# A change to a kernel

A Trainium2 kernel in Tile. Each change is traced through the code before it is run; then its result is given, and at the end why.

## The reference

~~~python
import jax, jax.numpy as jnp
from jax import lax
import numpy as np
D_MODEL = 1024
BATCH = 1
SEQ = 512
DEPTH = 1
CHUNK = 64
Q_BLOCK = 128
N_META = 16
SB_HEADS = 8
SB_HEAD_DIM = 64
GLA_HEADS = 4
GLA_HEAD_DK = 128
GLA_HEAD_DV = 256
GATE_RANK = 16
GATE_TAU = 16.0
D_FF = 2816
CONV_W = 3
N_BRANCHES = 2
EPS = 1e-6
SB_WIDTH = SB_HEADS * SB_HEAD_DIM
GLA_K_WIDTH = GLA_HEADS * GLA_HEAD_DK
GLA_V_WIDTH = GLA_HEADS * GLA_HEAD_DV
IN_WIDTHS = (SB_WIDTH, SB_WIDTH, SB_WIDTH, GLA_K_WIDTH, GLA_K_WIDTH, GLA_V_WIDTH, GLA_V_WIDTH, GATE_RANK, N_BRANCHES * D_MODEL)
IN_TOTAL = 3 * SB_WIDTH + 2 * GLA_K_WIDTH + 2 * GLA_V_WIDTH + GATE_RANK + N_BRANCHES * D_MODEL
kernel_name = "hybrid_stickbreak_gla_convffn_block"
def _rmsnorm(x, g):
    xf = x.astype(jnp.float32)
    y = xf * lax.rsqrt(jnp.mean(xf * xf, axis=-1, keepdims=True) + EPS)
    return (y * g.astype(jnp.float32)).astype(x.dtype)
def _split_cols(a, widths):
    outs, start = [], 0
    for w in widths:
        outs.append(a[..., start:start + w])
        start += w
    return outs
def _heads(a, n_heads):
    b, l, _ = a.shape
    return a.reshape(b, l, n_heads, -1).transpose(0, 2, 1, 3)
def _stick_breaking(q, k, v):
    b, h, lp, dh = q.shape
    nb = lp // Q_BLOCK
    scale = dh ** -0.5
    kpos = jnp.arange(lp)
    qb = q.reshape(b, h, nb, Q_BLOCK, dh).transpose(2, 0, 1, 3, 4)
    def block(args):
        qi, i = args
        z = jnp.einsum('bhqd,bhkd->bhqk', qi, k).astype(jnp.float32) * scale
        qpos = i * Q_BLOCK + jnp.arange(Q_BLOCK)
        strict = kpos[None, :] < qpos[:, None]
        u = jnp.where(strict, jax.nn.log_sigmoid(-z), 0.0)
        tail = lax.cumsum(u, axis=3, reverse=True) - u
        w = jnp.where(strict, jnp.exp(jax.nn.log_sigmoid(z) + tail), 0.0)
        return jnp.einsum('bhqk,bhkd->bhqd', w.astype(v.dtype), v)
    out = lax.map(block, (qb, jnp.arange(nb)))
    return out.transpose(1, 2, 0, 3, 4).reshape(b, h, lp, dh)
def _gla(q, k, v, g):
    b, h, lp, dk = q.shape
    dv = v.shape[-1]
    nc = lp // CHUNK
    def to_chunks(a):
        return a.reshape(b, h, nc, CHUNK, a.shape[-1]).transpose(2, 0, 1, 3, 4)
    qc, kc, vc, gc = to_chunks(q), to_chunks(k), to_chunks(v), to_chunks(g)
    causal = jnp.tril(jnp.ones((CHUNK, CHUNK), dtype=bool))
    def step(state, inp):
        qi, ki, vi, gi = inp
        cum = jnp.cumsum(gi, axis=2)
        diff = cum[:, :, :, None, :] - cum[:, :, None, :, :]
        decay = jnp.exp(jnp.where(causal[None, None, :, :, None], diff, -jnp.inf))
        att = jnp.einsum('bhtd,bhsd,bhtsd->bhts', qi, ki, decay)
        o = jnp.einsum('bhts,bhsv->bhtv', att, vi) + jnp.einsum('bhtd,bhdv->bhtv', qi * jnp.exp(cum), state)
        last = cum[:, :, -1:, :]
        state = jnp.exp(last[:, :, 0, :])[..., None] * state + jnp.einsum('bhsd,bhsv->bhdv', ki * jnp.exp(last - cum), vi)
        return state, o
    state0 = jnp.zeros((b, h, dk, dv), jnp.float32)
    _, oc = lax.scan(step, state0, (qc, kc, vc, gc))
    return oc.transpose(1, 2, 0, 3, 4).reshape(b, h, lp, dv)
def _causal_dwconv(a, w, bias):
    a_p = jnp.pad(a, ((0, 0), (CONV_W - 1, 0), (0, 0)))
    y = lax.conv_general_dilated(a_p, w[:, None, :].astype(a.dtype), window_strides=(1,), padding='VALID',
                                 dimension_numbers=('NWC', 'WIO', 'NWC'), feature_group_count=a.shape[-1])
    return y + bias.astype(a.dtype)
def setup_inputs(seed: int = 0) -> dict:
    key = jax.random.key(seed)
    ks = jax.random.split(key, 20)
    f32 = jnp.float32
    def nrm(k, shape, scale):
        return jax.random.normal(k, shape, f32) * scale
    def gain(k, n):
        return 1.0 + 0.02 * jax.random.normal(k, (DEPTH, n), f32)
    return {
        "x": nrm(ks[0], (BATCH, SEQ, D_MODEL), 1.0),
        "meta_tokens": nrm(ks[1], (N_META, D_MODEL), 1.0),
        "norm_mix_pre": gain(ks[2], D_MODEL),
        "w_in": nrm(ks[3], (DEPTH, D_MODEL, IN_TOTAL), D_MODEL ** -0.5),
        "w_gk_up": nrm(ks[4], (DEPTH, GATE_RANK, GLA_K_WIDTH), GATE_RANK ** -0.5),
        "b_gk": nrm(ks[5], (DEPTH, GLA_K_WIDTH), 0.1),
        "gla_head_norm": gain(ks[6], GLA_HEAD_DV),
        "w_sb_out": nrm(ks[7], (DEPTH, SB_WIDTH, D_MODEL), SB_WIDTH ** -0.5),
        "w_gla_out": nrm(ks[8], (DEPTH, GLA_V_WIDTH, D_MODEL), GLA_V_WIDTH ** -0.5),
        "w_o": nrm(ks[9], (DEPTH, D_MODEL, D_MODEL), D_MODEL ** -0.5),
        "norm_mix_post": gain(ks[10], D_MODEL),
        "norm_ffn_pre": gain(ks[11], D_MODEL),
        "w_ffn_up": nrm(ks[12], (DEPTH, D_MODEL, D_FF), D_MODEL ** -0.5),
        "w_ffn_gate": nrm(ks[13], (DEPTH, D_MODEL, D_FF), D_MODEL ** -0.5),
        "conv_w": nrm(ks[14], (DEPTH, CONV_W, D_FF), CONV_W ** -0.5),
        "conv_b": nrm(ks[15], (DEPTH, D_FF), 0.02),
        "w_ffn_down": nrm(ks[16], (DEPTH, D_FF, D_MODEL), D_FF ** -0.5),
        "norm_ffn_post": gain(ks[17], D_MODEL),
    }
def reference(x, meta_tokens, norm_mix_pre, w_in, w_gk_up, b_gk, gla_head_norm, w_sb_out, w_gla_out, w_o,
              norm_mix_post, norm_ffn_pre, w_ffn_up, w_ffn_gate, conv_w, conv_b, w_ffn_down, norm_ffn_post):
    b, s, _ = x.shape
    L = s + N_META
    Lp = -(-L // Q_BLOCK) * Q_BLOCK
    meta = jnp.broadcast_to(meta_tokens[None].astype(x.dtype), (b, N_META, D_MODEL))
    h = jnp.concatenate([meta, x], axis=1)
    for l in range(DEPTH):
        hn = _rmsnorm(h, norm_mix_pre[l])
        hn_p = jnp.pad(hn, ((0, 0), (0, Lp - L), (0, 0)))
        proj = hn_p @ w_in[l]
        sb_q, sb_k, sb_v, g_q, g_k, g_v, g_r, g_lr, merge = _split_cols(proj, IN_WIDTHS)
        sb = _stick_breaking(_heads(sb_q, SB_HEADS), _heads(sb_k, SB_HEADS), _heads(sb_v, SB_HEADS))
        sb = sb.transpose(0, 2, 1, 3).reshape(b, Lp, SB_WIDTH)[:, :L]
        glog = jax.nn.log_sigmoid((g_lr @ w_gk_up[l] + b_gk[l]).astype(jnp.float32)) / GATE_TAU
        gq = _heads(g_q, GLA_HEADS).astype(jnp.float32) * (GLA_HEAD_DK ** -0.5)
        gk = _heads(g_k, GLA_HEADS).astype(jnp.float32)
        gv = _heads(g_v, GLA_HEADS).astype(jnp.float32)
        o = _gla(gq, gk, gv, _heads(glog, GLA_HEADS))
        o = _rmsnorm(o, gla_head_norm[l])
        o = o.transpose(0, 2, 1, 3).reshape(b, Lp, GLA_V_WIDTH)[:, :L].astype(h.dtype)
        o = o * jax.nn.silu(g_r[:, :L])
        gates = jax.nn.sigmoid(merge[:, :L])
        gate_sb, gate_gla = gates[..., :D_MODEL], gates[..., D_MODEL:]
        mix = (gate_sb * (sb @ w_sb_out[l]) + gate_gla * (o @ w_gla_out[l])) @ w_o[l]
        h = h + _rmsnorm(mix, norm_mix_post[l])
        hn = _rmsnorm(h, norm_ffn_pre[l])
        up = hn @ w_ffn_up[l]
        act = jax.nn.gelu(_causal_dwconv(up, conv_w[l], conv_b[l]), approximate=True)
        ffn = (act * (hn @ w_ffn_gate[l])) @ w_ffn_down[l]
        h = h + _rmsnorm(ffn, norm_ffn_post[l])
    return h[:, N_META:]
_drawn_inputs = setup_inputs
def setup_inputs(seed=0):
    import zlib
    import numpy as np
    out = dict(_drawn_inputs(seed))
    spreads = {}
    factors = {'gla_head_norm': 4.892,
     'norm_mix_post': 3.547,
     'norm_ffn_pre': 3.407,
     'conv_b': 4.79,
     'norm_ffn_post': 4.973}
    for name, (base, spread) in spreads.items():
        noise = np.random.default_rng([zlib.crc32(name.encode()), seed]).standard_normal(out[name].shape)
        drawn = base * np.exp(spread * noise) if base else spread * noise
        out[name] = __import__('jax').numpy.asarray(drawn.astype(out[name].dtype))
    for name, factor in factors.items():
        out[name] = (out[name] * factor).astype(out[name].dtype)
    return out
~~~

## The kernel

This version passes the check below. Parts that the changes do not touch are left out, as marked.

~~~python
import math
from contextlib import ExitStack
import concourse.bass as bass
import concourse.tile as tile
from concourse import mybir
from concourse.masks import make_identity
from concourse._compat import with_exitstack
F32 = mybir.dt.float32
F32R = mybir.dt.float32r
I32 = mybir.dt.int32
AF = mybir.ActivationFunctionType
ALU = mybir.AluOpType
PSUM = bass.MemoryType.PSUM
P = 128
D = 1024
KT = D // P
NM = 16
SEQ = 512
T = NM + SEQ
SPLIT = 272
T0 = 14
TQ = T - T0
ALL = ((0, SPLIT), (SPLIT, T))
LATE = ((T0, SPLIT), (SPLIT, T))
OUTS = ((0, SPLIT - T0), (SPLIT - T0, TQ))
FFNS = ((0, 256), (256, TQ))
SBH, SBD = 8, 64
GH, GK, GV = 4, 128, 256
RANK = 16
FF = 2816
FT = FF // P
EPS = 1e-6
SET_LN_EXP = 6
C_SBQ, C_SBK, C_SBV = 0, 512, 1024
C_GQ, C_GK, C_GV, C_GR, C_LR = 1536, 2048, 2560, 3584, 4608
C_MSB, C_MGLA = 4624, 5648
CHUNKS = [(0, 128), (128, 128), (256, 128), (384, 128), (512, 16)]
WARM = 6
EASY = 4
GA = 3
CUT = 12
WIDE, LEVELS = (64, 32), (16, 8, 4, 2, 1)
@with_exitstack
def block_kernel(ctx: ExitStack, tc: tile.TileContext, x, meta_tokens, norm_mix_pre, w_in, w_gk_up, b_gk,
# ... lines 45 to 53 left out
    psm = ctx.enter_context(tc.tile_pool(name="psm", bufs=2, space=PSUM))
    pss = ctx.enter_context(tc.tile_pool(name="pss", bufs=2, space=PSUM))
    cst = ctx.enter_context(tc.tile_pool(name="cst", bufs=1))
    wp = ctx.enter_context(tc.tile_pool(name="wp", bufs=3))
    def mmt(name):
        return psm.tile([P, 1024], F32, tag="mm", name=name)
    def pst(name, tag="s"):
        return pss.tile([P, 512], F32, tag=tag, name=name)
    def f32(ap):
        return ap.bitcast(F32)
    def load_w(src, nk, name, hi_out=None, lo_out=None, lo_eng=pool, into=None):
        ncol = src.shape[-1]
        raw = wp.tile([P, nk, ncol], F32, tag="raw", name=f"raw_{name}")
        sp.dma_start(raw, src)
        if hi_out is None:
            hi_out = (into or wp).tile([P, nk, ncol], F32R, tag="wh", name=f"wh_{name}", bufs=2)
            lo_out = (into or wp).tile([P, nk, ncol], F32R, tag="wl", name=f"wl_{name}", bufs=2)
        act.copy(hi_out, raw)
        lo_eng.tensor_tensor(out=lo_out, in0=raw, in1=f32(hi_out), op=ALU.subtract)
        return hi_out, lo_out
    def cols(w, c0, n=P):
        return w[:, c0 : c0 + n].rearrange("(k p) m -> p k m", p=P)
    def wrows(w, k0, nk, c0, c1):
        return w[k0 * P : (k0 + nk) * P, c0:c1].rearrange("(k p) m -> p k m", p=P)
    def proj(w, xh, xl, segs, name, apart=False):
        wh, wl = w
        nk, m = wh.shape[1], wh.shape[2]
        (l0, l1), (_, l2) = segs
        pt = mmt(f"pt_{name}")
        segs = [(pt[:m, 512 - l1 + l0 : 512], l0, l1), (pt[:m, 512 : 512 + l2 - l1], l1, l2)]
        steps = [(k, a, b) for k in range(nk) for a, b in ((wh, xh), (wh, xl), (wl, xh))]
        for grp in ([[s] for s in segs] if apart else [segs]):
            for n, (k, a, b) in enumerate(steps):
                for dst, lo, hi in grp:
                    pe.matmul(dst, a[:, k, :], b[:, k, lo:hi], start=n == 0, stop=n == len(steps) - 1)
        return pt[:m, 512 - l1 + l0 : 512 + l2 - l1]
    last_exp = [None]
    def rstd_of(pl, ss, n, name, between=None):
        shp = list(ss.shape)
        r0 = pl.tile(shp, F32, tag=f"rs_r{shp[1]}", name=f"r0_{name}")
        act.activation(r0, ss, AF.Ln, scale=1.0 / n, bias=epst[: shp[0]])
        last_exp[0] = act.activation(r0, r0, AF.Exp, scale=-0.5)
        v = pl.tile(shp, F32, tag=f"rs_v{shp[1]}", name=f"v_{name}")
# ... lines 97 to 99 left out
        a = pl.tile(shp, F32, tag=f"rs_a{shp[1]}", name=f"a_{name}")
# ... lines 101 to 106 left out
        return a
    def split(hi, lo, src):
        act.copy(hi, src)
        dve.tensor_tensor(out=lo, in0=src, in1=f32(hi), op=ALU.subtract)
    def split_v(hi, lo, src):
        dve.tensor_copy(hi, src)
        dve.tensor_tensor(out=lo, in0=src, in1=f32(hi), op=ALU.subtract)
    def tables(n):
        return act.add_instruction(mybir.InstLoadActFuncSet(
            act_func_set_id=n, name=nc.get_next_instruction_name(), engine=mybir.EngineType.Activation, ins=[], outs=[]))
    def sigmoid(pl, x, m, nm, bufs=1, tag="lse", out=None):
        e = pl.tile(list(x.shape), F32, tag=tag, name=f"lse{nm}", bufs=bufs)
# ... lines 119 to 130 left out
    epst = cst.tile([P, 1], F32, name="epst")
    dve.memset(epst, EPS)
    tables(SET_LN_EXP)
    ident = cst.tile([P, P], F32, name="ident")
    make_identity(nc, ident)
    p00 = ExitStack()
    p0c = p00.enter_context(tc.tile_pool(name="p0c", bufs=1, side="right"))
    tri = cst.tile([P, P], F32R, name="tri")
    neg1 = cst.tile([P, P], F32R, name="neg1")
    ucum = cst.tile([P, P], F32, name="ucum")
    tmpc = p0c.tile([P, P], F32, name="tmpc")
    pool.memset(tmpc, -1.0)
    pool.tensor_copy(neg1, tmpc)
    pool.affine_select(out=tmpc, in_=tmpc, compare_op=ALU.is_ge, fill=0.0, base=0, pattern=[[-1, P]], channel_multiplier=1)
    pool.tensor_copy(tri, tmpc)
    pool.memset(ucum, 1.0 / 16.0)
    pool.affine_select(out=ucum, in_=ucum, compare_op=ALU.is_ge, fill=0.0, base=0, pattern=[[1, P]], channel_multiplier=-1)
    ghT = cst.tile([P, 2], F32, name="ghT")
    cw = cst.tile([P, 4, FT], F32, name="cw")
    p1 = ExitStack()
    ph = p1.enter_context(tc.tile_pool(name="ph", bufs=1))
    hnh = ph.tile([P, KT, T], F32R, name="hnh")
    hnl = ph.tile([P, KT, T], F32R, name="hnl")
    gT = cst.tile([P, KT], F32, name="gT")
    g1T = cst.tile([P, KT], F32, name="g1T")
    g2T = cst.tile([P, KT], F32, name="g2T")
    mT = cst.tile([P, NM - T0, KT], F32, name="mT")
    last_yg = [None]
    last_hi = [None]
    def split_g(pl, hi, lo, src, g, nm, lo_eng=dve):
        y = pl.tile([P, *src.shape[1:]], F32, tag="yg", name=f"yg{nm}", bufs=4)
        last_yg[0] = dve.tensor_tensor(out=y, in0=src, in1=g.unsqueeze(2).broadcast_to(list(src.shape)), op=ALU.mult)
        last_hi[0] = act.copy(hi, y)
        return lo_eng.tensor_tensor(out=lo, in0=y, in1=f32(hi), op=ALU.subtract)
    def diagonal(pl, r, n, nm):
        d = pl.tile([P, P], F32, tag="dr", name=f"dr{nm}", bufs=2)
        dve.tensor_scalar(out=d[:n, :n], in0=ident[:n, :n], scalar1=r, scalar2=None, op0=ALU.mult)
        return d[:n, :n]
    with tc.tile_pool(name="p0", bufs=2, side="right") as p0:
        xts = {i: p0.tile([P, D], F32, name=f"xt{i}", bufs=1) for i in range(1, 5)}
        xm = p0.tile([P, P], F32, name="xm", bufs=1)
        g8 = p0.tile([KT, P], F32, name="g8", bufs=1)
# ... lines 173 to 176 left out
        def warm(n, nm):
            tp = pst(f"warm{nm}", "z")
            for _ in range(n):
                pe.matmul(tp[:, :P], ident, ident, start=True, stop=True)
        warm(10, 0)
        tp = pst("g")
        pe.transpose(tp[:, :KT], g8, ident[:KT, :KT])
        act.copy(gT, tp[:, :KT])
        same = p0.tile([P, P], F32, name="same", bufs=1)
        pool.memset(same, 1.0)
        sv = same.rearrange("p (t k) -> p t k", k=KT)
        pool.affine_select(out=sv, in_=sv, compare_op=ALU.is_ge, fill=0.0, base=0, pattern=[[-KT, NM], [0, KT]], channel_multiplier=1)
        sel = pool.affine_select(out=sv, in_=sv, compare_op=ALU.is_ge, fill=0.0, base=KT - 1, pattern=[[KT, NM], [0, KT]], channel_multiplier=-1)
        def stats(i, after=None):
            xt = xts.get(i, xm)
            junk = p0.tile([P, D], F32, tag="junk", name=f"junk{i}", bufs=1)
            ss = p0.tile([P, 1], F32, tag="ss", name=f"ss{i}")
            with tc.issue_after(after.ins) if after else ExitStack():
                act.activation(junk[:, : xt.shape[1]], xt, AF.Square, accum_out=ss)
            if not i:
                tp = pst("ssm")
                pe.matmul(tp[:, :1], same, ss, start=True, stop=True)
                ss = tp[:, :1]
            return diagonal(p0, rstd_of(p0, ss, D, f"in{i}"), P, f"in{i}")
        def turned(i, dr):
            if not i:
                tp = pst("tpm")
                last_tp[0] = pe.matmul(tp[:, :P], xm, dr, start=True, stop=True)
                split_g(p0, hnh[:, :, :NM], hnl[:, :, :NM], tp[:, :P].rearrange("p (t k) -> p k t", k=KT), gT, "m")
                return
            t = slice(NM + (i - 1) * P, NM + i * P)
            for b in range(2):
                tp = pst(f"tp{i}_{b}", "sz"[i % 2])
                for k in range(4):
                    c = (4 * b + k) * P
                    last_tp[0] = pe.matmul(tp[:, k * P : (k + 1) * P], xts[i][:, c : c + P], dr, start=True, stop=True)
                ks = slice(4 * b, 4 * b + 4)
                low = split_g(p0, hnh[:, ks, t], hnl[:, ks, t], tp.rearrange("p (k t) -> p k t", k=4), gT[:, ks], f"{i}_{b}", LO[i][b])
            return low
        last_tp = [None]
        LO = {1: (pool, pool), 2: (dve, pool), 3: (dve, pool), 4: (dve, pool)}
# ... lines 218 to 236 left out
        cr = p0.tile([FT, 4, P], F32, name="cr", bufs=1)
# ... lines 238 to 240 left out
        for t, src in ((ghT, gla_head_norm[0]), (g1T, norm_mix_post[0]), (g2T, norm_ffn_pre[0]), (mT, meta_tokens[T0:, :])):
            n = src.shape[0] // P if len(src.shape) == 1 else src.shape[0] * KT
            r = p0.tile([n, P], F32, name=f"small{len(small)}", bufs=1)
            sp.dma_start(r, src.rearrange("(k p) -> k p" if len(src.shape) == 1 else "t (k p) -> (t k) p", p=P))
            small.append((t, r, n))
        with tc.issue_after(last_tp[0].ins):
            tp = pst("cwt")
            for r in range(4):
                pe.transpose(tp[:, r * FT : (r + 1) * FT], cr[:, r, :], ident[:FT, :FT])
            o = 4 * FT
            for t, r, n in small:
                pe.transpose(tp[:, o : o + n], r, ident[:n, :n])
                o += n
        act.copy(cw, tp[:, : 4 * FT].rearrange("p (r m) -> p r m", r=4))
        o = 4 * FT
        for t, r, n in small:
            src = tp[:, o : o + n]
            dve.tensor_copy(t, src.rearrange("p (t k) -> p t k", k=KT) if t is mT else src)
            o += n
    p00.close()
    p2 = ExitStack()
    po_ = p2.enter_context(tc.tile_pool(name="po_", bufs=1, side="right"))
    oh = po_.tile([P, 8, TQ], F32R, name="oh")
    ol = po_.tile([P, 8, TQ], F32R, name="ol")
    pst_ = p2.enter_context(tc.tile_pool(name="stg", bufs=1, side="right"))
    def sb_proj(j):
        r = []
        for nm, c0 in (("k", C_SBK), ("q", C_SBQ), ("v", C_SBV)):
            t = pst_.tile([P, T], F32, tag=nm, name=f"raw_{nm}{j}")
            act.copy(t, proj(load_w(cols(w_in, c0 + j * P), KT, f"s{nm}{j}"), hnh, hnl, ALL, f"s{nm}{j}"))
            r.append(t)
        return r
    with ExitStack() as pgs:
        pgc = pgs.enter_context(tc.tile_pool(name="pgc", bufs=1))
        mk = {}
        mkd = pgc.tile([P, T], F32, name="mkd")
        for h in LEVELS:
            with tc.issue_after(low4.ins) if h < EASY else ExitStack():
                m = pgc.tile([P, 264], F32, name=f"mk{h}")
                pool.memset(m, 1.0)
                v3 = m[:, :64].rearrange("p (b i) -> p b i", i=h)
                pool.affine_select(out=v3, in_=v3, compare_op=ALU.is_ge, fill=0.0, base=0,
                                   pattern=[[-2 * h, 64 // h], [0, h]], channel_multiplier=1)
                pool.affine_select(out=v3, in_=v3, compare_op=ALU.is_ge, fill=0.0, base=h - 1,
                                   pattern=[[2 * h, 64 // h], [0, h]], channel_multiplier=-1)
                if h <= 8:
                    vt = m[:, 256:264].rearrange("p (b i) -> p b i", i=h)
                    pool.affine_select(out=vt, in_=vt, compare_op=ALU.is_ge, fill=0.0, base=-112,
                                       pattern=[[-2 * h, 8 // h], [0, h]], channel_multiplier=1)
                    pool.affine_select(out=vt, in_=vt, compare_op=ALU.is_ge, fill=0.0, base=112 + h - 1,
                                       pattern=[[2 * h, 8 // h], [0, h]], channel_multiplier=-1)
                with tc.issue_after(last_yg[0].ins):
                    dve.tensor_copy(m[:, 64:256].rearrange("p (c t) -> p c t", c=3), m[:, :64].unsqueeze(1).broadcast_to([P, 3, 64]))
                mk[h] = m
        with ExitStack():
            pool.memset(mkd, 1.0)
            pool.affine_select(out=mkd[:, 512:], in_=mkd[:, 512:], compare_op=ALU.is_equal, fill=0.0, base=-112,
                               pattern=[[-1, 16]], channel_multiplier=1)
        with tc.issue_after(last_yg[0].ins):
            dve.tensor_copy(mkd[:, :512].rearrange("p (c t) -> p c t", c=4), ident.unsqueeze(1).broadcast_to([P, 4, P]))
        G = pgc.tile([P, 5, 512], F32, name="G")
        with tc.tile_pool(name="plr", bufs=2) as plr:
            wst = plr.tile([P, KT, 48], F32R, name="wst", bufs=1)
            pool.memset(f32(wst), 0.0)
            rlr = plr.tile([P, KT, RANK], F32, name="rlr", bufs=1)
# ... lines 306 to 310 left out
            wg = plr.tile([P, 512], F32R, name="wg", bufs=1)
            pool.memset(f32(wg), 0.0)
            rwg = plr.tile([RANK, 512], F32, name="rwg", bufs=1)
# ... lines 314 to 318 left out
            bbc = plr.tile([P, 512], F32, name="bbc", bufs=1)
            sp.dma_start(bbc, b_gk[0].partition_broadcast(P))
            gst = plr.tile([P, T], F32R, name="gst", bufs=1)
            pool.memset(f32(gst), 0.0)
            for lo, hi in ALL:
                lr = pst(f"lr{lo}", "z")[:, : hi - lo]
                for k in range(KT):
                    for b, xx in enumerate((hnh, hnl)):
                        pe.matmul(lr[:48], wst[:, k, :], xx[:, k, lo:hi], start=k == 0 and b == 0, stop=k == KT - 1 and b == 1)
                act.copy(gst[0:RANK, lo:hi], lr[0:RANK])
                act.copy(gst[64 : 64 + RANK, lo:hi], lr[0:RANK])
                act.copy(gst[96 : 96 + RANK, lo:hi], lr[32 : 32 + RANK])
                dve.tensor_tensor(out=gst[32 : 32 + RANK, lo:hi], in0=lr[0:RANK], in1=f32(gst[0:RANK, lo:hi]), op=ALU.subtract)
            for c, (t, n) in enumerate(CHUNKS):
                pc = pst(f"pg{c}", "sz"[c % 2])
                pe.matmul(pc[:n], gst[:, t : t + n], wg, start=True, stop=True)
                X = plr.tile([P, 512], F32, tag="X", name=f"X{c}", bufs=5)
                dve.tensor_tensor(out=X[:n], in0=pc[:n], in1=bbc[:n], op=ALU.add)
                e = plr.tile([P, 512], F32, tag="e", name=f"e{c}", bufs=5)
# ... lines 338 to 341 left out
        def gla_proj(h):
            r = []
            for nm, c0, sc in (("k", C_GK + h * P, 1.0), ("q", C_GQ + h * P, GK ** -0.5)):
                w = first[nm] if h == 0 else load_w(cols(w_in, c0), KT, f"g{nm}{h}")
                pt = proj(w, hnh, hnl, ALL, f"g{nm}{h}", apart=h == 0)
                t = pgc.tile([P, T], F32, tag=f"g{nm}", name=f"g{nm}{h}", bufs=2)
                act.mul(t, pt, sc)
                r.append(t)
            vT = pgc.tile([P, 2, T], F32, tag="gv", name=f"gv{h}", bufs=2)
            for u in range(2):
                pt = proj(load_w(cols(w_in, C_GV + (2 * h + u) * P), KT, f"gv{h}_{u}", lo_eng=pool if h or u else dve), hnh, hnl, ALL, f"gv{h}_{u}")
                act.copy(vT[:, u, :], pt)
            return (*r, vT)
        pg = pgs.enter_context(tc.tile_pool(name="pg", bufs=1))
        kts = [pg.tile([P, T], F32, name=f"kt{i}") for i in range(2)]
        for kt in kts:
            pool.memset(kt, 0.0)
        def gla(h, k, q, vT):
            pt = mmt(f"cum{h}")
            for c, (t, n) in enumerate(CHUNKS):
                pe.matmul(pt[:, t : t + n], G[:n, c, h * P : (h + 1) * P], ucum[:n, :n], start=True, stop=True)
            cum = pg.tile([P, T], F32, tag="cum", name=f"cum{h}", bufs=1)
            act.copy(cum, pt[:, :T])
            attT = pg.tile([P, T], F32, tag="attT", name=f"attT{h}", bufs=1)
            pool.memset(attT, 0.0)
            def factors(lv, n, kt):
                nb = n // (2 * lv)
                cv = cum[:, :n].rearrange("p (b l) -> p b l", l=2 * lv)
                Dt = pg.tile([P, T], F32, tag="D", name=f"D{h}_{lv}", bufs=2)
# ... lines 371 to 374 left out
                qt = pg.tile([P, 264], F32, tag="qt", name=f"qt{h}_{lv}", bufs=2)
                kv = k[:, :n].rearrange("p (b l) -> p b l", l=2 * lv)
                qv = q[:, :n].rearrange("p (b l) -> p b l", l=2 * lv)
                ktv = kt[:, :n].rearrange("p (b l) -> p b l", l=2 * lv)
                qtv = qt[:, : n // 2].rearrange("p (b l) -> p b l", l=lv)
                dve.tensor_tensor(out=ktv[:, :, :lv], in0=kv[:, :, :lv], in1=dv[:, :, :lv], op=ALU.mult)
                dve.tensor_tensor(out=qtv, in0=qv[:, :, lv:], in1=dv[:, :, lv:], op=ALU.mult)
                return qt
            av = attT[:, :512].rearrange("p (c t) -> p c t", c=4)
            for lv in WIDE:
                kt = kts[lv == 32]
                qt = factors(lv, 512, kt)
                pl = pst(f"pl{h}_{lv}", "z")
                for b in range(4 * 64 // lv):
                    c, r = divmod(b * lv, 64)
                    pe.matmul(pl[2 * r : 2 * r + lv, c * lv : c * lv + lv], kt[:, 2 * lv * b : 2 * lv * b + lv],
                              qt[:, b * lv : b * lv + lv], start=True, stop=True, skip_group_check=True)
                for r in range(0, 128, 2 * lv):
                    act.copy(av[r : r + lv, :, r + lv : r + 2 * lv], pl[r : r + lv, : 4 * lv].rearrange("p (c t) -> p c t", c=4))
            for i, lv in enumerate(LEVELS):
                n = 512 if lv >= 16 else T
                kt = kts[i % 2]
                qt = factors(lv, n, kt)
                pl = pst(f"pl{h}_{lv}", "z")
                for c in range(4):
                    pe.matmul(pl[:, c * 64 : c * 64 + 64], kt[:, c * P : (c + 1) * P], qt[:, c * 64 : c * 64 + 64], start=True, stop=True)
                if n == T:
                    pe.matmul(pl[:, 256:264], kt[:, 400:528], qt[:, 256:264], start=True, stop=True)
                dve.copy_predicated(attT[:, :n].rearrange("p (b l) -> p b l", l=2 * lv)[:, :, lv:],
                                    mk[lv][:, : n // 2].rearrange("p (b l) -> p b l", l=lv).bitcast(I32),
                                    pl[:, : n // 2].rearrange("p (b l) -> p b l", l=lv))
            pt = mmt(f"dg{h}")
            for c, (t, n) in enumerate(CHUNKS):
                s0 = t if n == P else T - P
                pe.matmul(pt[:, t : t + n], k[:, s0 : s0 + P], q[:, t : t + n], start=True, stop=True)
            dve.copy_predicated(attT, mkd.bitcast(I32), pt[:, :T])
            ah = pg.tile([P, T], F32R, tag="ah", name=f"ah{h}", bufs=1)
            al = pg.tile([P, T], F32R, tag="al", name=f"al{h}", bufs=1)
            split(ah, al, attT)
            vh = pg.tile([P, 5, GV], F32R, tag="vh", name=f"vh{h}", bufs=1)
            vl = pg.tile([P, 5, GV], F32R, tag="vl", name=f"vl{h}", bufs=1)
            for c0, ncs in ((0, 2), (2, 2), (4, 1)):
                tp = pst(f"vt{h}_{c0}")
                for c in range(ncs):
                    t = CHUNKS[c0 + c][0] if c0 + c < 4 else T - P
                    for u in range(2):
                        pe.transpose(tp[:, (2 * c + u) * P : (2 * c + u + 1) * P], vT[:, u, t : t + P], ident)
                tv = tp[:, : ncs * GV].rearrange("p (c v) -> p c v", c=ncs)
                split(vh[:, c0 : c0 + ncs, :], vl[:, c0 : c0 + ncs, :], tv)
            eq = pg.tile([P, T], F32, tag="D", name=f"eq{h}", bufs=2)
            act.activation(eq[:, P:], cum[:, P:], AF.Exp)
            dve.tensor_tensor(out=eq[:, P:], in0=eq[:, P:], in1=q[:, P:], op=ALU.mult)
            qh = pg.tile([P, T - P], F32R, tag="qh", name=f"qh{h}", bufs=1)
            ql = pg.tile([P, T - P], F32R, tag="ql", name=f"ql{h}", bufs=1)
            split(qh, ql, eq[:, P:])
            el = pg.tile([P, 4], F32, tag="el", name=f"el{h}", bufs=2)
            cc = cum[:, :512].rearrange("p (c t) -> p c t", c=4)
            act.activation(el.unsqueeze(2), cc[:, :, P - 1 : P], AF.Exp)
            kd = pg.tile([P, T], F32, tag="D", name=f"kd{h}", bufs=2)
# ... lines 434 to 438 left out
            for c in range(4):
                pe.transpose(tp[:, c * P : (c + 1) * P], kd[:, c * P : (c + 1) * P], ident)
            kh = pg.tile([P, 512], F32R, tag="kh", name=f"kh{h}", bufs=1)
            kl = pg.tile([P, 512], F32R, tag="kl", name=f"kl{h}", bufs=1)
            split(kh, kl, tp)
            ob = pg.tile([P, 5, GV], F32, tag="ob", name=f"ob{h}", bufs=1)
            ss = pg.tile([P, 5], F32, tag="ss", name=f"gss{h}", bufs=2)
            dve.memset(ss, 1.0)
            junk = pg.tile([P, GV], F32, tag="gj", name=f"gj{h}", bufs=1)
            S = None
            for c, (t, n) in enumerate(CHUNKS):
                po = pst(f"po{h}_{c}")
                ops = [(ah[:, t : t + n], vh[:, c, :]), (ah[:, t : t + n], vl[:, c, :]), (al[:, t : t + n], vh[:, c, :])]
                if c:
                    a, b = qh[:, t - P : t - P + n], ql[:, t - P : t - P + n]
                    ops += [(a, Sh), (a, Sl), (b, Sh)]
                for i, (a, b) in enumerate(ops):
                    pe.matmul(po[:n, :GV], a, b, start=i == 0, stop=i == len(ops) - 1)
                act.activation(junk[:n], po[:n, :GV], AF.Square, accum_out=ss[:n, c : c + 1])
                dve.tensor_copy(ob[:n, c, :], po[:n, :GV])
                if c < 4:
                    pu = pst(f"pu{h}_{c}", "z")
                    a, b = kh[:, c * P : (c + 1) * P], kl[:, c * P : (c + 1) * P]
                    for i, (aa, bb) in enumerate(((a, vh), (a, vl), (b, vh))):
                        pe.matmul(pu[:, :GV], aa, bb[:, c, :], start=i == 0, stop=i == 2)
                    Sn = pg.tile([P, GV], F32, tag="S", name=f"S{h}_{c}", bufs=2)
                    if c == 0:
                        dve.tensor_copy(Sn, pu[:, :GV])
                    else:
                        dve.scalar_tensor_tensor(out=Sn, in0=S, scalar=el[:, c : c + 1], in1=pu[:, :GV], op0=ALU.mult, op1=ALU.add)
                    S = Sn
                    Sh = pg.tile([P, GV], F32R, tag="Sh", name=f"Sh{h}_{c}", bufs=2)
                    Sl = pg.tile([P, GV], F32R, tag="Sl", name=f"Sl{h}_{c}", bufs=2)
                    split_v(Sh, Sl, S)
            r = rstd_of(pg, ss, GV, f"o{h}")
            sr = pg.tile([P, 2, TQ], F32, tag="sr", name=f"sr{h}", bufs=2)
            for u in (2 * h, 2 * h + 1):
# ... lines 476 to 480 left out
            for c0, ncs in ((0, 2), (2, 2), (4, 1)):
                tp = pst(f"ot{h}_{c0}")
                for c in range(ncs):
                    t, n = CHUNKS[c0 + c]
                    dr = diagonal(pg, r[:n, c0 + c : c0 + c + 1], n, f"o{h}_{c0 + c}")
                    for u in range(2):
                        pe.matmul(tp[:, (2 * u + c) * P : (2 * u + c) * P + n], ob[:n, c0 + c, u * P : (u + 1) * P], dr, start=True, stop=True)
                t, e = CHUNKS[c0][0], CHUNKS[c0 + ncs - 1][0] + CHUNKS[c0 + ncs - 1][1]
                lo = max(t, T0)
                d = (slice(None), slice(2 * h, 2 * h + 2), slice(lo - T0, e - T0))
                g = pg.tile([P, 2, 256], F32, tag="gated", name=f"gated{h}_{c0}", bufs=1)[:, :, : e - lo]
                dve.tensor_tensor(out=g, in0=tp.rearrange("p (u t) -> p u t", u=2)[:, :, lo - t : e - t], in1=sr[:, :, lo - T0 : e - T0], op=ALU.mult)
                split(oh[d], ol[d], g)
        kqv = gla_proj(0)
        for h in range(GH):
            gla(h, *kqv)
            kqv = gla_proj(h + 1) if h + 1 < GH else sb_proj(0)
    pm = p1.enter_context(tc.tile_pool(name="pm", bufs=1))
    sbh = pm.tile([P, 4, T], F32R, name="sbh")
    sbl = pm.tile([P, 4, T], F32R, name="sbl")
    tg = pm.tile([P, 8, TQ], F32, name="tg")
    with tc.tile_pool(name="pa", bufs=1) as pa:
        def sb_parts(j, k, q, v):
            ks = pa.tile([P, 2, T], F32R, tag="ks", name=f"ks{j}")
            qh = pa.tile([P, 2, T], F32R, tag="qh", name=f"qh{j}")
            ql = pa.tile([P, 2, T], F32R, tag="ql", name=f"ql{j}")
            sc = SBD ** -0.5
            for hd in range(2):
                o, n = slice(64 * hd, 64 * hd + 64), slice(64 - 64 * hd, 128 - 64 * hd)
                act.copy(ks[o, hd, :], k[o])
                dve.tensor_tensor(out=ks[n, hd, :], in0=k[o], in1=f32(ks[o, hd, :]), op=ALU.subtract)
# ... lines 512 to 515 left out
            vs = pa.tile([P, 5, 2, P], F32R, tag="vs", name=f"vs{j}")
            for c0, ncs, rows in ((0, 4, P), (4, 1, 16)):
                tp = pst(f"svt{j}_{c0}")
                for c in range(ncs):
                    pe.transpose(tp[:rows, c * P : (c + 1) * P], v[:, (c0 + c) * P : (c0 + c) * P + rows], ident)
                tv = tp[:rows, : ncs * P].rearrange("p (c h d) -> p c h d", c=ncs, h=2)
                split(vs[:rows, c0 : c0 + ncs, :, 0:64], vs[:rows, c0 : c0 + ncs, :, 64:128], tv)
            return ks, qh, ql, vs
        def logits(dst, w, hd, ks, qs, st):
            for i in range(2):
                pe.matmul(dst, w[0][:, hd, ks], w[1 + i][:, hd, qs], start=st and i == 0, stop=False, skip_group_check=True)
        def softplus(z, n, rows, nm, i):
            e = pa.tile([P, 512], F32, tag="e", name=f"e{nm}", bufs=2)
            act.activation(e[:rows, :n], z, AF.Abs)
            act.activation(e[:rows, :n], e[:rows, :n], AF.Exp, scale=-1.0)
            act.activation(e[:rows, :n], e[:rows, :n], AF.Ln, bias=1.0)
            v = pa.tile([P, 512], F32, tag="v", name=f"v{nm}", bufs=2)
            dve.scalar_tensor_tensor(out=v[:rows, :n], in0=z, scalar=0.0, in1=e[:rows, :n], op0=ALU.max, op1=ALU.add)
            return v
        def strict(ap, base, pattern):
            pool.affine_select(out=ap, in_=ap, compare_op=ALU.is_ge, fill=0.0, base=base, pattern=pattern, channel_multiplier=-1)
        def parts(src, tag, nm, rows, n, shape, bufs=1):
            hi = pa.tile(shape, F32R, tag=tag + "h", name=f"{tag}h{nm}", bufs=bufs)
            lo = pa.tile(shape, F32R, tag=tag + "l", name=f"{tag}l{nm}", bufs=bufs)
            split_v(hi[:rows, :n], lo[:rows, :n], src)
            return hi, lo
        def two(dst, lhs, hl, c1):
            for i in range(2):
                pe.matmul(dst, lhs, hl[i][c1], start=False, stop=False, skip_group_check=True)
        def weights(z, rows, n, nm, masks, tag, bufs, later=()):
            w = pa.tile([P, 512], F32, tag="w", name=f"w{nm}", bufs=2)
            act.activation(w[:rows, :n], z, AF.Exp)
            masks(w)
            for c, f in later:
                dve.tensor_tensor(out=w[:rows, c], in0=w[:rows, c], in1=f, op=ALU.mult)
            return parts(w[:rows, :n], tag, nm, rows, n, [P, n], bufs)
        def passed(nm, vp, rows, n, cs, tag):
            s = pst(f"s{nm}")[:, :n]
            for i in range(2):
                pe.matmul(s, neg1[:rows, :], vp[i][:rows, cs], start=i == 0, stop=i == 1)
            e = pa.tile([P, n], F32, tag=f"E{tag}", name=f"E{nm}")
            act.activation(e, s, AF.Exp)
            return e
        def sb(j, ks, qh, ql, vs):
            qk = (ks, qh, ql)
            S = slice
            o32 = pa.tile([P, T], F32, tag="o32", name=f"o32_{j}")
# ... lines 563 to 581 left out
            def mask3(w):
                w = w[:, :288].rearrange("p (h t) -> p h t", h=2)
                strict(w[:, :, :P], -1, [[0, 2], [1, P]])
                dve.tensor_tensor(out=w[:, :, P:], in0=w[:, :, P:], in1=e4, op=ALU.mult)
# ... lines 586 to 592 left out
            def add_halves(hd, src, t0, n):
                lo = pa.tile([64, 512], F32, tag="lo", name=f"lo{j}_{hd}_{t0}")
                act.copy(lo[:, :n], src[64:128])
                dve.tensor_tensor(out=o32[64 * hd : 64 * hd + 64, t0 : t0 + n], in0=src[0:64], in1=lo[:, :n], op=ALU.add)
            for hd in range(2):
                add_halves(hd, pm16[:, 16 * hd : 16 * hd + 16], 0, 16)
# ... lines 599 to 630 left out
        def gated_gla(j):
            pt = proj(load_w(cols(w_in, C_MGLA + j * P), KT, f"mg{j}"), hnh, hnl, LATE, f"mg{j}")
            e = sigmoid(pa, pt, tg[:, j, :], f"g{j}")
            pt = proj(load_w(cols(w_gla_out, j * P), 8, f"go{j}"), oh, ol, OUTS, f"go{j}")
            dve.tensor_tensor(out=tg[:, j, :], in0=pt, in1=e, op=ALU.mult)
# ... lines 636 to 644 left out
        pe_ = p2.enter_context(tc.tile_pool(name="pe_", bufs=1, side="right"))
        gates, mh, ml = {}, {}, {}
        def gate_sb(j):
            gates[j] = pe_.tile([P, TQ], F32, tag=f"mh{j}", name=f"gate{j}")
            m = pe_.tile([P, TQ], F32, tag=f"ml{j}", name=f"min{j}")
            pt = proj(load_w(cols(w_in, C_MSB + j * P), KT, f"ms{j}"), hnh, hnl, LATE, f"ms{j}")
            sigmoid(pe_, pt, m, f"s{j}", 2, out=gates[j])
        for j in range(8):
            gate_sb(j)
    pr = p2.enter_context(tc.tile_pool(name="pr", bufs=1, side="right"))
    woh = pr.tile([P, 8, 512], F32R, name="woh")
    wol = pr.tile([P, 8, 512], F32R, name="wol")
    mst = pr.tile([P, 8, 34], F32R, name="mst")
    pool.memset(f32(mst), 0.0)
    for j in range(8):
        e = pr.tile([P, TQ], F32, tag="e", name=f"mix{j}", bufs=2)
        pt = proj(load_w(cols(w_sb_out, j * P), 4, f"so{j}"), sbh, sbl, LATE, f"so{j}")
        dve.tensor_tensor(out=e, in0=pt, in1=gates[j], op=ALU.mult)
        dve.tensor_tensor(out=e, in0=e, in1=tg[:, j, :], op=ALU.add)
        mh[j] = pe_.tile([P, TQ], F32R, tag=f"mh{j}", name=f"mh{j}")
        ml[j] = pe_.tile([P, TQ], F32R, tag=f"ml{j}", name=f"ml{j}")
# ... lines 666 to 671 left out
    pf = ctx.enter_context(tc.tile_pool(name="pf", bufs=1))
    hb = pf.tile([P, 4, D], F32, name="hb")
    p3 = ExitStack()
    pn = p3.enter_context(tc.tile_pool(name="pn", bufs=1))
    h2h = pn.tile([P, KT, TQ], F32R, name="h2h")
    h2l = pn.tile([P, KT, TQ], F32R, name="h2l")
    wx = p3.enter_context(tc.tile_pool(name="wx", bufs=1))
    with tc.tile_pool(name="pw", bufs=1) as pw:
        g1bc = pw.tile([P, D], F32, name="g1bc")
        act.dma_start(g1bc, norm_mix_post[0].partition_broadcast(P))
        xr = pw.tile([P, 4, D], F32, name="xr")
        act.dma_start(xr, x.rearrange("(i p) d -> p i d", p=P))
        sq = pw.tile([P, 5, 2], F32, name="sq")
        sq2 = pw.tile([P, 5, 2], F32, name="sq2")
        def gained(i, pt, hf):
            c = slice(hf * 512, hf * 512 + 512)
            junk = pw.tile([P, 512], F32, tag="junk", name=f"wj{i}_{hf}")
            act.activation(junk, pt, AF.Square, accum_out=sq[:, i, hf : hf + 1])
            dve.tensor_tensor(out=hb[:, i - 1, c], in0=pt, in1=g1bc[:, c], op=ALU.mult)
        def whole(i, sq, nm):
            ss = pw.tile([P, 1], F32, tag="ss", name=f"{nm}{i}", bufs=2)
            dve.tensor_tensor(out=ss, in0=sq[:, i, 0:1], in1=sq[:, i, 1:2], op=ALU.add)
            return rstd_of(pw, ss, D, f"{nm}{i}")
        last_ht = {}
        def normed(i):
            t, h, xi = slice((i - 1) * P, i * P), hb[:, i - 1, :], xr[:, i - 1, :]
            r = whole(i, sq, "mix")
            for hf in range(2):
                c = slice(hf * 512, hf * 512 + 512)
                dve.scalar_tensor_tensor(out=h[:, c], in0=h[:, c], scalar=r, in1=xi[:, c], op0=ALU.mult, op1=ALU.add)
                junk = pw.tile([P, 512], F32, tag="junk", name=f"wk{i}_{hf}")
# ... lines 703 to 711 left out
        def mini(pa, pb):
            nt = NM - T0
            mx = pw.tile([34, D], F32, name="mx")
# ... lines 715 to 721 left out
            def rstd(src, nm):
                s = pw.tile([P, KT, nt], F32, tag="msq", name=f"msq{nm}")
                act.activation(s, src, AF.Square)
                tp = pst(f"ms{nm}")
                yield
                pe.matmul(tp[:, : nt * KT], ones, s.rearrange("p k t -> p (k t)"), start=True, stop=True)
                ss = pw.tile([P, nt], F32, tag="mss", name=f"mss{nm}")
                dve.tensor_reduce(out=ss, in_=tp[:, : nt * KT].rearrange("p (k t) -> p t k", t=nt), op=ALU.add, axis=mybir.AxisListType.X)
                return rstd_of(pw, ss, D, nm).unsqueeze(1).broadcast_to([P, KT, nt])
            h = pw.tile([P, KT, nt], F32, name="hm")
# ... lines 732 to 734 left out
            g = pw.tile([P, KT, nt], F32, name="hmg")
# ... lines 736 to 739 left out
        both = pw.tile([34, NM - T0], F32, name="both")
        dve.tensor_tensor(out=both, in0=ident[:34, 0:2], in1=ident[:34, 32:34], op=ALU.add)
        ones = pw.tile([P, P], F32, name="ones")
# ... lines 743 to 757 left out
        def second(i):
            if i:
                t = (i - 1) * P + NM - T0
                ops = [(m[k][:, t : t + P], w[:, k, :]) for k in range(8) for m, w in ((mh, woh), (mh, wol), (ml, woh))]
            else:
                ops = [(mst[:, k, :], w[:, k, :]) for k in range(8) for w in (woh, wol)]
            pt = pst(f"wob{i}", "z")
            for q, (a, b) in enumerate(ops):
                after = last_ht[1 if q < CUT else 2].ins if i == 4 else None
                with tc.issue_after(after) if after else ExitStack():
                    last_mm[0] = pe.matmul(pt[: P if i else 34], a, b, start=q == 0, stop=q == len(ops) - 1)
            return pt
# ... lines 770 to 787 left out
    pq = ctx.enter_context(tc.tile_pool(name="pq", bufs=1, side="right"))
    fh = pq.tile([P, FT, SEQ], F32R, name="fh")
    fl = pq.tile([P, FT, SEQ], F32R, name="fl")
    with tc.tile_pool(name="pu", bufs=2) as pu:
        for m in range(FT):
            pt = proj(load_w(cols(w_up, m * P), KT, f"up{m}", into=wx if m % 2 else None), h2h, h2l, FFNS, f"up{m}", apart=m < 2)
            y = pu.tile([P, SEQ], F32, tag="y", name=f"cy{m}")
# ... lines 795 to 813 left out
    with tc.tile_pool(name="pd", bufs=1) as pd:
        QC = 256
        wdh = pd.tile([P, FT, QC], F32R, name="wdh")
        wdl = pd.tile([P, FT, QC], F32R, name="wdl")
        pos = [mmt("d01"), mmt("d23")]
        p4 = [pst(f"dq{i}", "sz"[i % 2]) for i in range(4)]
        ssq = pd.tile([P, 4, 3], F32, name="ssq")
        def down(c0, ncol, dsts):
            step = 1024 // ncol
            for k0 in range(0, FT, step):
                nk = min(step, FT - k0)
                wh, wl = load_w(w_down[k0 * P : (k0 + nk) * P, c0 : c0 + ncol].rearrange("(k p) m -> p k m", p=P), nk, f"d{c0}_{k0}")
                for kk in range(nk):
                    k = k0 + kk
                    for i in range(4):
                        t = slice(i * P, i * P + P)
                        for q, (a, b) in enumerate(((fh, wh), (fh, wl), (fl, wh))):
                            pe.matmul(dsts[i], a[:, k, t], b[:, kk, :], start=k == 0 and q == 0, stop=k == FT - 1 and q == 2)
        g3bc = pd.tile([P, D], F32, name="g3bc")
        act.dma_start(g3bc, norm_ffn_post[0].partition_broadcast(P))
        junk = pd.tile([P, 512], F32, name="dj")
        yb = pd.tile([P, 4, D], F32, name="yb")
        def gain3(i, src, c0):
            n = src.shape[-1]
            dve.tensor_tensor(out=yb[:, i, c0 : c0 + n], in0=src, in1=g3bc[:, c0 : c0 + n], op=ALU.mult)
        def square(i, src, q):
            act.activation(junk[:, : src.shape[-1]], src, AF.Square, accum_out=ssq[:, i, q : q + 1])
# ... lines 841 to 853 left out
        pl = [mmt("e0"), pst("e1"), mmt("e2"), pst("e3", "z")]
        for i in range(4):
# ... lines 856 to 861 left out
            s1 = pd.tile([P, 1], F32, tag="s1", name=f"s1_{i}", bufs=2)
# ... lines 863 to 868 left out
_INS = ["x", "meta_tokens", "norm_mix_pre", "w_in", "w_gk_up", "b_gk", "gla_head_norm", "w_sb_out", "w_gla_out", "w_o",
        "norm_mix_post", "norm_ffn_pre", "w_ffn_up", "w_ffn_gate", "conv_w", "conv_b", "w_ffn_down", "norm_ffn_post"]
_OUTS = [((1, SEQ, D), "float32")]
def kernel(**inputs):
# ... lines 873 to 878 left out
    for name in _INS:
        a = _np.ascontiguousarray(inputs[name])
        arrays[f"in_{name}_dram"] = a
        args.append(nc.dram_tensor(f"in_{name}_dram", a.shape, mybir.dt.from_np(a.dtype), kind="ExternalInput").ap())
    for i, (shape, dtype) in enumerate(_OUTS):
        args.append(nc.dram_tensor(f"out_{i}_dram", shape, mybir.dt.from_np(_np.dtype(dtype)), kind="ExternalOutput").ap())
# ... lines 885 to 889 left out
~~~

## The check

Each version is built for the chip and then run in the instruction-level simulator with its race detector on. The run must end, and the outputs must be finite and agree with the reference within bounds. A version can fail by a data race, a semaphore race, a deadlock, NaN or inf, wrong values, a read of memory that it has not written, or a refusal by the build. The simulator fills memory that was never written with NaN and refuses most reads of bytes that still belong to an earlier tile. Tile gives a tile its slot at its first write; tiles of one tag take their slots in the order in which the code first writes them, while other ready work may be reordered; a deadlock over slots is found when the kernel is built. The race detector takes semaphore waits and drains, with what follows from them, as order. Queue order serves between TensorE's matmuls and transposes, except in the row-tile case below; on another engine it does not order a compute instruction's write after an earlier compute instruction's read, whatever the distance. It also counts as data races, when nothing orders them, two engines on one PSUM bank and 32-partition quadrant, reads included; two matmuls from different row tiles of one tiling mode into one bank and quadrant; and two Pool instructions in which different Q7 cores both read or both write the same 16 partitions, the cores being counted from each operand's start partition. A wait on an engine's compute instruction covers its earlier compute instructions. Most reads of SBUF or PSUM bytes last written under another tensor's name are refused, padding included.

## Change 1, to the kernel above

~~~diff
--- before.py
+++ after.py
@@ -285,16 +285,16 @@
                                    pattern=[[2 * h, 64 // h], [0, h]], channel_multiplier=-1)
                 if h <= 8:
                     vt = m[:, 256:264].rearrange("p (b i) -> p b i", i=h)
-                    pool.affine_select(out=vt, in_=vt, compare_op=ALU.is_ge, fill=0.0, base=-112,
+                    pool.affine_select(out=vt, in_=vt, compare_op=ALU.is_ge, fill=0.0, base=0,
                                        pattern=[[-2 * h, 8 // h], [0, h]], channel_multiplier=1)
-                    pool.affine_select(out=vt, in_=vt, compare_op=ALU.is_ge, fill=0.0, base=112 + h - 1,
+                    pool.affine_select(out=vt, in_=vt, compare_op=ALU.is_ge, fill=0.0, base=h - 1,
                                        pattern=[[2 * h, 8 // h], [0, h]], channel_multiplier=-1)
                 with tc.issue_after(last_yg[0].ins):
                     dve.tensor_copy(m[:, 64:256].rearrange("p (c t) -> p c t", c=3), m[:, :64].unsqueeze(1).broadcast_to([P, 3, 64]))
                 mk[h] = m
         with ExitStack():
             pool.memset(mkd, 1.0)
-            pool.affine_select(out=mkd[:, 512:], in_=mkd[:, 512:], compare_op=ALU.is_equal, fill=0.0, base=-112,
+            pool.affine_select(out=mkd[:, 512:], in_=mkd[:, 512:], compare_op=ALU.is_equal, fill=0.0, base=0,
                                pattern=[[-1, 16]], channel_multiplier=1)
         with tc.issue_after(last_yg[0].ins):
             dve.tensor_copy(mkd[:, :512].rearrange("p (c t) -> p c t", c=4), ident.unsqueeze(1).broadcast_to([P, 4, P]))
@@ -399,15 +399,17 @@
                 for c in range(4):
                     pe.matmul(pl[:, c * 64 : c * 64 + 64], kt[:, c * P : (c + 1) * P], qt[:, c * 64 : c * 64 + 64], start=True, stop=True)
                 if n == T:
-                    pe.matmul(pl[:, 256:264], kt[:, 400:528], qt[:, 256:264], start=True, stop=True)
-                dve.copy_predicated(attT[:, :n].rearrange("p (b l) -> p b l", l=2 * lv)[:, :, lv:],
-                                    mk[lv][:, : n // 2].rearrange("p (b l) -> p b l", l=lv).bitcast(I32),
-                                    pl[:, : n // 2].rearrange("p (b l) -> p b l", l=lv))
+                    pe.matmul(pl[:16, 256:264], kt[:, 512:T], qt[:, 256:264], start=True, stop=True)
+                for rows, lo, hi in ((P, 0, 512), (16, 512, n)):
+                    if lo < hi:
+                        dve.copy_predicated(attT[:rows, lo:hi].rearrange("p (b l) -> p b l", l=2 * lv)[:, :, lv:],
+                                            mk[lv][:rows, lo // 2 : hi // 2].rearrange("p (b l) -> p b l", l=lv).bitcast(I32),
+                                            pl[:rows, lo // 2 : hi // 2].rearrange("p (b l) -> p b l", l=lv))
             pt = mmt(f"dg{h}")
             for c, (t, n) in enumerate(CHUNKS):
-                s0 = t if n == P else T - P
-                pe.matmul(pt[:, t : t + n], k[:, s0 : s0 + P], q[:, t : t + n], start=True, stop=True)
-            dve.copy_predicated(attT, mkd.bitcast(I32), pt[:, :T])
+                pe.matmul(pt[:n, t : t + n], k[:, t : t + n], q[:, t : t + n], start=True, stop=True)
+            for rows, c in ((P, slice(0, 512)), (16, slice(512, T))):
+                dve.copy_predicated(attT[:rows, c], mkd[:rows, c].bitcast(I32), pt[:rows, c])
             ah = pg.tile([P, T], F32R, tag="ah", name=f"ah{h}", bufs=1)
             al = pg.tile([P, T], F32R, tag="al", name=f"al{h}", bufs=1)
             split(ah, al, attT)
@@ -415,12 +417,13 @@
             vl = pg.tile([P, 5, GV], F32R, tag="vl", name=f"vl{h}", bufs=1)
             for c0, ncs in ((0, 2), (2, 2), (4, 1)):
                 tp = pst(f"vt{h}_{c0}")
+                n = CHUNKS[c0][1]
                 for c in range(ncs):
-                    t = CHUNKS[c0 + c][0] if c0 + c < 4 else T - P
+                    t = CHUNKS[c0 + c][0]
                     for u in range(2):
-                        pe.transpose(tp[:, (2 * c + u) * P : (2 * c + u + 1) * P], vT[:, u, t : t + P], ident)
-                tv = tp[:, : ncs * GV].rearrange("p (c v) -> p c v", c=ncs)
-                split(vh[:, c0 : c0 + ncs, :], vl[:, c0 : c0 + ncs, :], tv)
+                        pe.transpose(tp[:n, (2 * c + u) * P : (2 * c + u + 1) * P], vT[:, u, t : t + n], ident)
+                tv = tp[:n, : ncs * GV].rearrange("p (c v) -> p c v", c=ncs)
+                split(vh[:n, c0 : c0 + ncs, :], vl[:n, c0 : c0 + ncs, :], tv)
             eq = pg.tile([P, T], F32, tag="D", name=f"eq{h}", bufs=2)
             act.activation(eq[:, P:], cum[:, P:], AF.Exp)
             dve.tensor_tensor(out=eq[:, P:], in0=eq[:, P:], in1=q[:, P:], op=ALU.mult)
@@ -448,7 +451,7 @@
             S = None
             for c, (t, n) in enumerate(CHUNKS):
                 po = pst(f"po{h}_{c}")
-                ops = [(ah[:, t : t + n], vh[:, c, :]), (ah[:, t : t + n], vl[:, c, :]), (al[:, t : t + n], vh[:, c, :])]
+                ops = [(a[:n, t : t + n], b[:n, c, :]) for a, b in ((ah, vh), (ah, vl), (al, vh))]
                 if c:
                     a, b = qh[:, t - P : t - P + n], ql[:, t - P : t - P + n]
                     ops += [(a, Sh), (a, Sl), (b, Sh)]
~~~

### Trace

**Step 1. Hunks in order.**
- Masks: `base=-112` becomes 0, `112 + h - 1` becomes `h - 1` in `vt` (columns 256:264 of `mk[h]`, h ≤ 8), and `mkd[:, 512:]` gets `base=0`.
- Levels: the tail matmul writes `pl[:16, 256:264]` from `kt[:, 512:T]`; the predicated copy becomes one of 128 rows over columns 0:512 and one of 16 rows over 512:n.
- Diagonal: each chunk uses its own keys and writes `pt[:n, t : t + n]`; that copy is split too.
- Values: chunk 4 transposes 16 tokens into `tp[:16]`, and `split` fills `vh[:16, 4]`, `vl[:16, 4]`.
- Output: the intra-chunk operands are cut to `[:n]`, so K = 16 at c = 4.

No tag, pool, tile shape or bufs changes.

**Step 2. Where do the last chunk's keys now sit?** Tokens 512..527 formerly occupied partitions 112..127, because the key window was 400:528. With `kt[:, 512:T]` as stationary operand, M = 16 and key 512+s falls on row s. For `vt` the first select keeps p − 2h·b − 0·i ≥ 0 and the second keeps h − 1 + 2h·b − p ≥ 0.
- h = 8: 8 // h = 1 block, rows 0..7.
- h = 4: b = 0 gives rows 0..3, b = 1 gives rows 8..11.
- h = 1: b = 0..7 gives row 2b.

These are the lower halves of the blocks, matched to queries in the upper halves. `mkd` keeps p − t = 0, rows 0..15. All three move by the same 112, so masks and rows agree.

**Step 3. Do the two level copies cover the same elements as the old one?**
- lv = 16: n = 512. The first trip covers 0:512; the second has lo = 512, hi = 512, and `if lo < hi` skips it. No tail is needed there.
- lv = 8: n = 528. The second trip views `attT[:16, 512:528]` as [16, 1, 16] and takes [:, :, 8:], giving [16, 1, 8]. The mask `mk[8][:16, 256:264]` gives [16, 1, 8], and `pl` likewise.
- lv = 4: [16, 2, 4] on all three.
- lv = 1: `attT` as [16, 8, 2] with [:, :, 1:] gives [16, 8, 1]; the mask and `pl` match.

Rows 16..127 of columns 512:528 stay at the value of `pool.memset(attT, 0.0)`. Nothing reads `pl[16:, 256:264]`. Columns match, and every byte read in `pl` was written by a matmul into the same tile.

**Step 4. Can stale keys leak through `kts`?** The two buffers alternate: lv = 8 uses `kts[1]` after lv = 32, and lv = 4 uses `kts[0]` after lv = 16. Columns 512:528 start at 0.0 and afterwards hold finite products from earlier levels in positions the current level does not write. Such positions are key rows in upper halves, which step 2 shows masked. `qt[:, 256:264]` is addressed as before. The middle of `factors` is left out, but its visible signature and writes do not change.

**Step 5. Is there a PSUM conflict in `pl`?** The `z` tile is one bank. Five PE matmuls write it and then two VectorE copies read it. The first copy reads columns 0:256 while the fifth matmul writes columns 256:264 of the same bank, quadrant 0. Do they meet? The fifth matmul precedes both copies in the code, and Tile serializes any same-bank pair of different engines within one tensor, so the copy waits for it. All five matmuls contract over 128 partitions, so no distinct row tiles arise. `start=True` clears only the accumulation bits of the bank in the quadrants written, as the Trainium skill's PSUM page states; nothing accumulates in `pl`, so data of the first four matmuls survives.

**Step 6. Diagonal.** c = 0: `pt[:128, 0:128]` from `k[:, 0:128]`, as before. c = 2: columns 256:384. c = 4: `pt[:16, 512:528]` from `k[:, 512:528]`, at the start of the second bank of the `mm` tile. The copies read `pt[:, 0:512]` and `pt[:16, 512:528]`, exactly what was written. Each copy has one PSUM input, and its SBUF operands start at partition 0, so neither the quadrant rule nor the one-PSUM-input limit is touched. `split(ah, al, attT)` then reads the whole tile; rows 16.. of the tail are the memset zeros.

**Step 7. Who writes what is read of `vh` and `vl`?** For c0 = 0 and 2, n = 128 and the slices are whole. For c0 = 4, n = `CHUNKS[4][1]` = 16, and `pe.transpose(tp[:16, u*128:...], vT[:, u, 512:528], ident)` takes [128, 16] to [16, 128], the form printed in `sb_parts` with `tp[:rows, ...]`. `tv` is [16, 1, 256], equal to `vh[:16, 4:5, :]`. Rows 16..127 of chunk 4 are now never written. Readers: the `ops` list takes `b[:n, c, :]`, 16 rows at c = 4; the state update reads `bb[:, c, :]` only under `if c < 4`. For h = 1 the same bytes are rewritten under `vh1` before the read. No unwritten row is reached.

**Step 8. Do names collide?** `n` is assigned before the transposes; after that loop it is 16, which is also what the CHUNKS loop left in it before, so the left-out lines 434 to 438 see the same value. `c` becomes a slice in the diagonal loop but is rebound by the value loop. `lo`, `hi` and `rows` are rebound before their later printed use. The comprehension's `a, b` are local to it, while `n`, `t`, `c` come from the function. `factors` takes its own `n`.

**Step 9. Does K change within one accumulation group matter?** At c = 4, three matmuls have K = 16, M = 16, then three with `a` = [128, 16] and `Sh` [128, 256] add into `po[:16, :256]`. Before, all six had K = 128. Could the short ones be separate row tiles? They all start at partition 0, so there is a single row position, and the K = 128 matmuls span the whole array. The forbidden case needs different row tiles of one tiling mode; here the small tile at row 0 and the full array are neither at different row positions nor in one mode. MATMULs complete in program order, per the skill's TensorE page. `start` on the first clears bits of quadrant 0 and the rest accumulate at the same columns. The sum is right: rows dropped from K multiplied zeros.

**Step 10. Space and order.** No tile grows. Two kinds of VectorE copies are added, each writing columns of `attT` disjoint from those of the 128-row copy it is split from, and their waits come from Tile. No block carrying a wait is removed, and slot order is unchanged.

**Step 11. Forecast.** No fault was found. The riskiest new access is the K = 16 group joined to the K = 128 group in one bank at c = 4; it closes by both starting at row 0. Next is the partly written `vh`, closed by `b[:n, c, :]` and `if c < 4`. The version should pass, with a small remainder for a tiling rule in that mixed group.

Verdict before the run: it passes the check (chance of passing: 90 in 100).

### Result

The version passed the check.

## Why change 1 passed

A near version gave wrong values:

~~~text
output 0 (1, 512, 1024): relative error 1.257e-01 (under 2e-2 is asked for); farthest at (0, 509, 465): -25.219636917114258 for -2.402421474456787
~~~

From that version to this one:

~~~diff
--- before.py
+++ after.py
@@ -286,5 +286,5 @@
                 if h <= 8:
                     vt = m[:, 256:264].rearrange("p (b i) -> p b i", i=h)
-                    pool.affine_select(out=vt, in_=vt, compare_op=ALU.is_ge, fill=0.0, base=-112,
+                    pool.affine_select(out=vt, in_=vt, compare_op=ALU.is_ge, fill=0.0, base=0,
                                        pattern=[[-2 * h, 8 // h], [0, h]], channel_multiplier=1)
                     pool.affine_select(out=vt, in_=vt, compare_op=ALU.is_ge, fill=0.0, base=h - 1,
~~~

The change moves the last chunk's 16 keys from PSUM rows 112..127 (window `kt[:, 400:528]`) to rows 0..15 (`kt[:, 512:T]`). The rule comes from the code: every mask that selects those rows must move by the same 112. The two `affine_select` calls on `vt` together keep a band of rows, so each needs its own new base.

The near version had `base=h - 1` in the second call but still `base=-112` in the first. For block b the first then keeps p ≥ 112 + 2hb and the second p ≤ h − 1 + 2hb, at most 15 − h. No row meets both, so the tail mask is all zero for h = 8, 4, 2 and 1. `copy_predicated` then writes nothing in columns 512:528, and these entries keep the zeros of `pool.memset(attT, 0.0)`. Only the diagonal, placed by `mkd`, survives there.

The message fits: its farthest element, output row 509, is token 525, inside the chunk that starts at 512. The values are finite but wrong.

With `base=0` the band is rows 2hb..2hb + h − 1, which matches the new `pl[:16, 256:264]`. The other narrowed accesses also agree: `vh` rows from 16 of chunk 4 are unwritten, but `b[:n, c, :]` and `if c < 4` keep readers away.

The trace in hindsight. The forecast was right. Step 2 decided it: it evaluated both selects with the new bases, gave rows 0..7 for h = 8, rows 0..3 and 8..11 for h = 4, and row 2b for h = 1, and compared them with the moved keys. These recount correctly. The pass settles, for the checker only, step 9's doubt about mixing K = 16 and K = 128 matmuls in one bank; a chip run is not run. Step 4 leaned in part on `factors`, whose middle is left out, and said so.

To carry over. When a change moves an operand to other partitions, recompute both bounds of every mask band that selects those rows, for the first and last block; one bound left at the old offset can empty the mask silently.
